# A change to a kernel

A Trainium2 kernel in raw Bass. Each change is traced through the code before it is run; then its result is given, and at the end why.

## The inputs

From the reference program:

~~~python
D_MODEL = 1024
BATCH = 1
SEQ = 1024
DEPTH = 1
MLA_HEADS = 8
MLA_NOPE = 64
MLA_ROPE = 32
MLA_V = 64
MLA_Q_RANK = 256
MLA_KV_RANK = 128
ROPE_THETA = 10000.0
DIFF_HEADS = 4
DIFF_HEAD_DIM = 64
DIFF_V = 2 * DIFF_HEAD_DIM
T5_BUCKETS = 32
T5_MAX_DIST = 128
N_EXPERTS = 32
TOP_K = 4
D_EXPERT = 1024
SWIGLU_LIMIT = 7.0
SWIGLU_ALPHA = 1.702
Q_BLOCK = 128
EXPERT_BLOCK = 128
NORM_EPS = 1e-5
NEG_INF = -1e30
OFF_KV = MLA_Q_RANK
OFF_DQ = OFF_KV + MLA_KV_RANK + MLA_ROPE
OFF_DK = OFF_DQ + DIFF_HEADS * 2 * DIFF_HEAD_DIM
OFF_DV = OFF_DK + DIFF_HEADS * 2 * DIFF_HEAD_DIM
OFF_GATE = OFF_DV + DIFF_HEADS * DIFF_V
IN_TOTAL = OFF_GATE + 2 * D_MODEL
IN_SPLITS = (OFF_KV, OFF_DQ, OFF_DK, OFF_DV, OFF_GATE)
kernel_name = "hybrid_mla_diffattn_t5_moe"
_drawn_inputs = setup_inputs
def setup_inputs(seed: int = 0) -> dict:
    key = jax.random.key(seed)
    ks = jax.random.split(key, 24)
    f32 = jnp.float32
    def nrm(k, shape, scale):
        return jax.random.normal(k, shape, f32) * scale
    mla_q_out = MLA_HEADS * (MLA_NOPE + MLA_ROPE)
    mla_kv_out = MLA_HEADS * (MLA_NOPE + MLA_V)
    x = jax.random.normal(ks[0], (BATCH, SEQ, D_MODEL), f32)
    offset = jax.random.randint(ks[1], (BATCH, 1), 0, 4096, dtype=jnp.int32)
    positions = (offset + jnp.arange(SEQ, dtype=jnp.int32)[None, :]).astype(jnp.int32)
    return {
        "x": x,
        "positions": positions,
        "norm_mix": 1.0 + nrm(ks[2], (DEPTH, D_MODEL), 0.02),
        "w_in": nrm(ks[3], (DEPTH, D_MODEL, IN_TOTAL), D_MODEL ** -0.5),
        "mla_q_norm": 1.0 + nrm(ks[4], (DEPTH, MLA_Q_RANK), 0.02),
        "w_q_b": nrm(ks[5], (DEPTH, MLA_Q_RANK, mla_q_out), MLA_Q_RANK ** -0.5),
        "mla_kv_norm": 1.0 + nrm(ks[6], (DEPTH, MLA_KV_RANK), 0.02),
        "w_kv_b": nrm(ks[7], (DEPTH, MLA_KV_RANK, mla_kv_out), MLA_KV_RANK ** -0.5),
        "diff_lambda": nrm(ks[8], (DEPTH, 4, DIFF_HEAD_DIM), 0.1),
        "diff_subln": 1.0 + nrm(ks[9], (DEPTH, DIFF_V), 0.02),
        "rel_bias": nrm(ks[10], (T5_BUCKETS, DIFF_HEADS), 0.5),
        "w_up_mla": nrm(ks[11], (DEPTH, MLA_HEADS * MLA_V, D_MODEL), (MLA_HEADS * MLA_V) ** -0.5),
        "w_up_diff": nrm(ks[12], (DEPTH, DIFF_HEADS * DIFF_V, D_MODEL), (DIFF_HEADS * DIFF_V) ** -0.5),
        "w_out": nrm(ks[13], (DEPTH, D_MODEL, D_MODEL), D_MODEL ** -0.5),
        "norm_ffn": 1.0 + nrm(ks[14], (DEPTH, D_MODEL), 0.02),
        "w_router": nrm(ks[15], (DEPTH, D_MODEL, N_EXPERTS), D_MODEL ** -0.5),
        "b_router": nrm(ks[16], (DEPTH, N_EXPERTS), 0.01),
        "w1": nrm(ks[17], (DEPTH, N_EXPERTS, D_MODEL, 2 * D_EXPERT), D_MODEL ** -0.5),
        "b1": nrm(ks[18], (DEPTH, N_EXPERTS, 2 * D_EXPERT), 0.02),
        "w2": nrm(ks[19], (DEPTH, N_EXPERTS, D_EXPERT, D_MODEL), D_EXPERT ** -0.5),
        "b2": nrm(ks[20], (DEPTH, N_EXPERTS, D_MODEL), 0.02),
        "norm_final": 1.0 + nrm(ks[21], (D_MODEL,), 0.02),
    }
def setup_inputs(seed=0):
    import zlib
    import numpy as np
    out = dict(_drawn_inputs(seed))
    spreads = {}
    factors = {'mla_q_norm': 4.626,
     'mla_kv_norm': 4.683,
     'b1': 16.43,
     'b2': 18.856,
     'norm_final': 20.755,
     'diff_subln': 16.491,
     'b_router': 3.928,
     'norm_ffn': 4.101}
    for name, (base, spread) in spreads.items():
        noise = np.random.default_rng([zlib.crc32(name.encode()), seed]).standard_normal(out[name].shape)
        drawn = base * np.exp(spread * noise) if base else spread * noise
        out[name] = __import__('jax').numpy.asarray(drawn.astype(out[name].dtype))
    for name, factor in factors.items():
        out[name] = (out[name] * factor).astype(out[name].dtype)
    return out
~~~

## The kernel

This version passes the check below. Parts that the changes do not touch are left out, as marked.

~~~python
from contextlib import ExitStack
import numpy as np
import concourse.bass as bass
from concourse import mybir
F32 = mybir.dt.float32
I32 = mybir.dt.int32
U32 = mybir.dt.uint32
ALU = mybir.AluOpType
ACT = mybir.ActivationFunctionType
AX = mybir.AxisListType.X
P = 128
SEQ = 1024
D = 1024
KT = D // P
TT = SEQ // P
HALF = 512
EPS = 1e-5
NEG = -1e30
MLA_HEADS, NOPE, ROPE, MLA_V = 8, 64, 32, 64
Q_RANK, KV_RANK = 256, 128
HEAD_QK = NOPE + ROPE
DIFF_HEADS, DIFF_DIM, DIFF_V = 4, 64, 128
# ... lines 23 to 32 left out
EXPERTS, TOP_K, D_EXP = 32, 4, 1024
FT = D_EXP // P
LIMIT, ALPHA = 7.0, 1.702
JOB = 256
JH = JOB // P
# ... lines 38 to 48 left out
R = 16384
RING_SLOT = 4096
# ... lines 51 to 86 left out
        self.x, self.positions, self.norm_mix, self.w_in = a["x"], a["positions"], a["norm_mix"], a["w_in"]
# ... lines 88 to 91 left out
        self.w1, self.b1, self.w2, self.b2, self.norm_final = a["w1"], a["b1"], a["w2"], a["b2"], a["norm_final"]
# ... lines 93 to 97 left out
        self.sem, self.count = sem, count
class Chain:
    def __init__(self, eng, sem, base=0):
        self.eng, self.sem, self.n = eng, sem, base
# ... lines 102 to 110 left out
def parts(g, scope, n, rows=8):
    g.parts = [scope.enter_context(g.nc.sbuf_tensor(f"parts{s}_{g.generation}", [P, rows * SEQ], mybir.dt.float32r)) for s in range(n)]
# ... lines 113 to 117 left out
    g.sem = lambda name: ctx.enter_context(nc.semaphore(name))
# ... lines 119 to 122 left out
    g.before = g.sb("before", [P, P])
# ... lines 124 to 136 left out
    g.job_expert, g.job_place, g.job_count = (g.sb(n, [P, JOBS + 2], I32) for n in ("job_expert", "job_place", "job_count"))
    g.entries, g.rows = g.sb("entries", [P, (JOBS + 2) * 2 * JH]), g.sb("rows", [P, 2 * JH], I32)
    g.w_in = [g.sem(f"w_in{s}") for s in range(RING_SLOTS)]
# ... lines 140 to 152 left out
def at(g, off, n):
    for tensor, start in zip(g.arena, SEGMENTS):
        if start <= off and off + n <= start + tensor.shape[1]:
            return tensor[:, off - start:off - start + n]
    raise ValueError("a region lies across segments of the arena")
def tiled(g, off, a, n):
    return at(g, off, a * n).rearrange("p (a n) -> p a n", a=a)
def bank(g, b, n=1):
    return g.banks[:, b * HALF:(b + n) * HALF]
DV_EARLY = 3
def stage_front(g, io):
# ... lines 164 to 175 left out
        g.sem(n) for n in ("projected", "lat_out", "lat_sq", "lat_sum", "lat_root", "lat_done"))
    row_made, row_out, row_moved, row_flipped, bias_made, bias_masked = (
        g.sem(n) for n in ("row_made", "row_out", "row_moved", "row_flipped", "bias_made", "bias_masked"))
    g.row_made, g.row_out = row_made, row_out
    value_made, value_out, angles, trig, steps = (
        g.sem(n) for n in ("value_made", "value_out", "angles", "trig", "latent_steps"))
# ... lines 182 to 188 left out
    rows = g.rope
# ... lines 190 to 198 left out
    toeplitz = nc.dram_tensor("bias_by_distance", (DIFF_HEADS, 384), F32).ap()
    with nc.Block() as block:
        @block.sync
        def _(sp):
# ... lines 203 to 216 left out
            for h in range(DIFF_HEADS):
                src = bass.AP(tensor=toeplitz.tensor, offset=h * 384, ap=[[1, P], [1, 256]])
# ... lines 219 to 331 left out
        def _(dve):
# ... lines 333 to 363 left out
            def argument(quarter, out):
                chain.step(nc.vector.tensor_scalar(turns_i, angle, 1.0 / turn, quarter, ALU.mult, ALU.add))
                chain.step(nc.vector.tensor_copy(turns, turns_i))
                src = angle
                for part in (part1, part2, part3):
                    chain.step(nc.vector.scalar_tensor_tensor(out=out, in0=turns, scalar=-float(part), in1=src, op0=ALU.mult, op1=ALU.add))
                    src = out
# ... lines 371 to 447 left out
def make_pair_biases(g, dve):
# ... lines 449 to 455 left out
    with dve.Fori(0, TT) as i:
# ... lines 457 to 460 left out
        for h in range(DIFF_HEADS):
            chain.step(nc.vector.tensor_scalar(v.acc, v.mask, v.rel[:, h:h + 1], None, ALU.add))
            for b, least in enumerate(thresholds()):
                col = b * DIFF_HEADS + h
# ... lines 465 to 474 left out
        for to, step, col, n in ((0, NOPE, 0, NOPE), (2 * NOPE, ROPE, NOPE, ROPE),
                                 (2 * NOPE + 2 * ROPE, ROPE, NOPE + half, half),
                                 (2 * NOPE + 2 * ROPE + half, ROPE, NOPE, half)):
# ... lines 478 to 505 left out
def stage_mla(g, io):
# ... lines 507 to 509 left out
        g.sem(n) for n in ("side_made", "side_taken", "q_rotated", "rot_steps"))
# ... lines 511 to 529 left out
    with nc.Block() as block:
# ... lines 531 to 693 left out
        def _(act):
            def attend(general):
                end, late_before = key_range(general)
                def side(n):
# ... lines 698 to 705 left out
                    for j in range(2):
                        src = unit_bank(n)[j * NOPE:(j + 1) * NOPE]
# ... lines 708 to 743 left out
def unit_plan(general):
    ahead = 4 if general else 2
    fill = [([], []) for u in range(DIFF_STEPS)]
    if general:
        for u in range(24):
            ks = [(4 + u // 2, 4 * (u % 2) + k) for k in range(4)]
# ... lines 750 to 775 left out
def stage_diff(g, io):
# ... lines 777 to 787 left out
    first, second = slice(0, DIFF_DIM), slice(DIFF_DIM, P)
# ... lines 789 to 793 left out
    with nc.Block() as block:
# ... lines 795 to 801 left out
        def _(pool):
            def bring_biases(general):
# ... lines 804 to 806 left out
                with pool.Fori(0, DIFF_HEADS) as h:
                    for i in range(TT):
                        pool.wait_ge(scored, HALVES * h + (2 * i + 1))
                        pool.sem_inc(g.carried, 1)
                        pool.dma_start(pair_bias[:, i % 2, :].unsqueeze(1), io.pair_bias.rearrange("h (i p) k -> p h i k", p=P)[:, bass.ds(h + 1, 1), i, :]).then_inc(g.general_dma, 16)
                        pool.wait_ge(g.general_dma, DIFF_BIASES_IN + 16 * (TT * h + (i + 1)))
                        pool.sem_inc(g.carried, 1)
# ... lines 814 to 886 left out
        def _(dve):
# ... lines 888 to 894 left out
            nc.vector.tensor_scalar(g.lam[:, 5:6], g.lam[:, 4:5], -LAMBDA_INIT, None, ALU.add).then_inc(lam_steps, 1)
            dve.wait_ge(lam_steps, 3)
            nc.vector.tensor_copy(g.lam[:, 6:7], g.lam[:, 5:6]).then_inc(y_out, 2)
            def attend(general):
                end, late_before = key_range(general)
                ahead, fill, done = unit_plan(general)
                def low(n):
                    h, kind, c = unit_of(n, general)
                    cols, src = slice(c * HALF, (c + 1) * HALF), unit_bank(n, general)
                    dve.wait_ge(hi_made, n + 1)
                    if kind == KEY:
                        k0, k1 = k_c[h % 2]
                        nc.vector.tensor_tensor(k_low[h % 2][0][first, cols], src[first], k0[first, cols], ALU.subtract)
                        nc.vector.tensor_tensor(k_low[h % 2][1][second, cols], src[second], k1[second, cols], ALU.subtract).then_inc(lo_made, 1)
# ... lines 909 to 913 left out
                def row_max(u):
                    h, i = divmod(u, TT)
                    keys, near = (end(i) + 1) * P, 0 if general else max(0, i - 1) * P
                    for c in range(2):
# ... lines 918 to 920 left out
                        if general:
                            dve.wait_ge(g.general_dma, DIFF_BIASES_IN + 16 * (u + 1))
                            nc.vector.tensor_tensor(sc, sc, pair_bias[:, i % 2, :], ALU.add).then_inc(biased, 1)
                        else:
                            nc.vector.tensor_tensor(sc[:, near:keys], sc[:, near:keys],
                                                    bias_t[:, h, 2 * P - (keys - near):2 * P], ALU.add).then_inc(biased, 1)
                        dve.wait_ge(biased, s + 1)
                        nc.vector.reduce_max(neg_max[:, s % HALVES:s % HALVES + 1], sc[:, 0:keys], AX, negate=True).then_inc(max_known, 1)
                def combine(u):
# ... lines 930 to 937 left out
                    nc.vector.scalar_tensor_tensor(out=prob[:, s, 0:keys], in0=prob[:, s + 1, 0:keys], scalar=share[:, i:i + 1],
                                                   in1=prob[:, s, 0:keys], op0=ALU.mult, op1=ALU.add).then_inc(combined, 1)
# ... lines 940 to 970 left out
        def _(act):
            nc.scalar.activation(g.lam[:, 2:4], g.lam[:, 0:2], ACT.Exp).then_inc(lam_steps, 1)
            def attend(general):
                end, late_before = key_range(general)
                ahead, fill, done = unit_plan(general)
                def high(n):
                    h, kind, c = unit_of(n, general)
                    cols, src = slice(c * HALF, (c + 1) * HALF), unit_bank(n, general)
# ... lines 979 to 1001 left out
                def copy_early(u):
                    keys = min(HALF, (end(u % TT) + 1) * P)
                    act.wait_ge(turned0, u + 1)
                    nc.scalar.activation(prob_t[:, u % 2, 0:keys], bank(g, 4)[:, 0:keys], ACT.Copy).then_inc(pt_act, 1)
# ... lines 1006 to 1026 left out
def stage_merge(g, io):
# ... lines 1028 to 1033 left out
    made, gated, scaled, merged = (g.sem("merge_" + n) for n in ("made", "gated", "scaled", "merged"))
# ... lines 1035 to 1041 left out
    w_in = io.w_in.rearrange("(k p) n -> p k n", p=P)
    w_um, w_ud = (a.rearrange("(k p) n -> p k n", p=P) for a in (io.w_up_mla, io.w_up_diff))
    with nc.Block() as block:
        @block.sync
        def _(sp):
            def load(f, s):
                for dst, src, col in zip(w[s], (w_in, w_in, w_um, w_ud), (OFF_GATE, OFF_GATE + D, 0, 0)):
                    sp.dma_start(dst, src[:, :, bass.ds(f * P + col, P)]).then_inc(w_tile[s], 16)
            load(0, 0)
            load(1, 1)
            with sp.Fori(1, KT // 2) as i:
                for s in range(2):
                    sp.wait_ge(made, 4 * i + 2 * s)
                    load(2 * i + s, s)
            sp.wait_ge(made, 2 * KT)
            sp.dma_start(at(g, W_OUT, OUT_FIRST * D).rearrange("p (k n) -> p k n", n=D), out_weights(io)[:, 0:OUT_FIRST, :]).then_inc(g.w_out_in[0], 16)
        @block.tensor
        def _(pe):
            for n in range(16):
                a, h = divmod(n, 2)
                src = y_m if a < 4 else y_d
# ... lines 1063 to 1071 left out
            pe.sem_inc(made, 2)
            with pe.Fori(0, KT // 2) as i:
                for s in range(2):
                    pe.wait_ge(w_tile[s], 64 * i + 64)
                    halves = [slice(h * HALF, (h + 1) * HALF) for h in range(2)]
# ... lines 1077 to 1084 left out
                    for h, cols in enumerate(halves):
# ... lines 1086 to 1090 left out
                        last.then_inc(made, 1)
        @block.scalar
        def _(act):
# ... lines 1094 to 1102 left out
            for k in range(KT):
                nc.scalar.activation(h_hi[:, k, :], ht[:, k, :], ACT.Copy).then_inc(h_hi_ready, 1)
            def high(s, rounds):
                act.wait_ge(w_tile[s], 64 * rounds + 64)
                nc.scalar.activation(w_parts[:, s, 0], at(g, W_MERGE + 3072 * s, 2 * SEQ).rearrange("p (b k n) -> p b k n", b=2, k=KT),
                                     ACT.Copy).then_inc(w_hi_ready, 1)
            def gates(i, last):
                for s in range(2):
                    if not (last and s == 1):
                        act.wait_ge(made, 4 * i + 2 * s + 2)
                        high(1 - s, i + s)
                    for u in (2 * s, 2 * s + 1):
                        act.wait_ge(made, 4 * i + u + 3)
# ... lines 1116 to 1122 left out
        def _(dve):
            dve.sem_inc(merged, 2)
# ... lines 1125 to 1147 left out
            def merge(i, last):
                for s in range(2):
                    if not (last and s == 1):
                        low(2 * i + s + 1, 1 - s)
                    for h in range(2):
# ... lines 1153 to 1157 left out
                        nc.vector.tensor_tensor(out[:, bass.ds(2 * i + s, 1), h * HALF:(h + 1) * HALF], gate[:, 2 * h, :],
                                                gate[:, 2 * h + 1, :], ALU.add).then_inc(merged, 1)
# ... lines 1160 to 1180 left out
def stage_out(g, io):
# ... lines 1182 to 1187 left out
    made, added, squared, rooted, normed, turned, h2t_ready, scored, biased, chosen = (
        g.sem("out_" + n) for n in ("made", "added", "squared", "rooted", "normed", "turned", "h2t_ready", "scored", "biased", "chosen"))
# ... lines 1190 to 1218 left out
    before, perm = at(g, ORDER + 256, JOBS)[0:JOBS], at(g, ORDER + 320, JOBS)[0:JOBS]
    rank_of, key_of = at(g, ORDER + 384, 1)[0:JOBS], at(g, ORDER + 400, 1)[0:JOBS]
    code_of = at(g, ORDER + 448, P)[0:JOBS]
    with nc.Block() as block:
        @block.sync
        def _(sp):
# ... lines 1225 to 1238 left out
            for dst, src in ((at(g, B_IN + 2 * D_EXP, D)[0:EXPERTS], io.b2), (at(g, B_IN, 2 * D_EXP)[0:EXPERTS], io.b1)):
                sp.dma_start(dst, src).then_inc(g.bias_in, 16)
# ... lines 1241 to 1244 left out
        def _(pool):
# ... lines 1246 to 1278 left out
            pool.dma_start(first, io.lists[0:JOB, :].rearrange("(h p) c -> p h c", p=P)).then_inc(g.ent_in, 16)
            pool.wait_ge(g.ent_in, 16)
            nc.gpsimd.tensor_copy(g.rows[:, 0:JH], first.bitcast(I32)[:, :, 0]).then_inc(g.rows_known, 1)
# ... lines 1282 to 1284 left out
        def _(pe):
            def project(t):
# ... lines 1287 to 1294 left out
                last.then_inc(made, 1)
# ... lines 1296 to 1343 left out
            for t in range(TT):
# ... lines 1345 to 1351 left out
                if t == 6:
                    pe.wait_ge(keyed.sem, keyed.count + 1)
                    nc.tensor.transpose(bank(g, 3)[0:JOBS, 0:P], key, g.ident[:, :])
                    nc.tensor.transpose(bank(g, 3)[0:JOBS, P:2 * P], code, g.ident[:, :]).then_inc(counted, 1)
            pe.wait_ge(keyed.sem, keyed.count + 2)
            nc.tensor.matmul(bank(g, 0)[:, 0:JOBS], code_of, perm, start=True, stop=True).then_inc(counted, 1)
        @block.scalar
        def _(act):
# ... lines 1360 to 1375 left out
            nc.scalar.activation(gates_t, bank(g, 2, 2)[0:EXPERTS], ACT.Copy).then_inc(gates_out, 1)
            for t in range(TT):
                act.wait_ge(bias_made, t + 1)
                nc.scalar.activation(x2[:, t, :], bank(g, 4 + 2 * (t % 2), 2), ACT.Copy).then_inc(based, 1)
        @block.vector
        def _(dve):
            chain = g.chain = Chain(dve, chain_s)
            def add(t):
# ... lines 1384 to 1387 left out
                dve.wait_ge(made, t + 1)
                dve.wait_ge(x_in[s], 16 * (t // 2) + 16)
                nc.vector.tensor_tensor(x2[:, t, :], bank(g, 2 * s, 2), x[:, s, :], ALU.add).then_inc(added, 1)
# ... lines 1391 to 1394 left out
            def copy(t):
                dve.wait_ge(turned, t + 1)
                nc.vector.tensor_tensor(h2t[:, t % 2], bank(g, 4, 2).rearrange("p (k t) -> p k t", k=KT),
                                        g.gain_ffn[:, :].unsqueeze(2).broadcast_to([P, KT, P]), ALU.mult).then_inc(h2t_ready, 1)
            def choose(t):
                dve.wait_ge(scored, t + 1)
                nc.vector.tensor_tensor(logits[:, t, :], bank(g, 6)[:, 0:EXPERTS], b_r, ALU.add).then_inc(biased, 1)
# ... lines 1402 to 1406 left out
            def member_of(t):
# ... lines 1408 to 1415 left out
                nc.vector.tensor_tensor(earlier[:, t + 1, :], earlier[:, t, :], member[:, t, :], ALU.add).then_inc(ranked, 1)
# ... lines 1417 to 1496 left out
            nc.vector.scalar_tensor_tensor(out=code, in0=place_f, scalar=float(CODE), in1=code, op0=ALU.mult, op1=ALU.add).then_inc(keyed.sem, 1)
            dve.wait_ge(keyed.sem, keyed.count + 1)
            dve.wait_ge(bias_turned, 1)
            src = bank(g, 2)[:, :].rearrange("p (f e) -> p e f", e=EXPERTS)
            chain.step(nc.vector.tensor_copy(b1_t[:, :, 0:FT], src[:, :, 0:FT]))
            chain.step(nc.vector.tensor_scalar(b1_t[:, :, FT:], src[:, :, FT:], 1.0, None, ALU.add))
# ... lines 1503 to 1505 left out
            chain.step(nc.vector.tensor_scalar(before, key[0:JOBS], key_of, None, ALU.is_gt))
            chain.step(nc.vector.reduce_sum(rank_of, before, AX))
            nc.vector.tensor_scalar(perm, job_id[0:JOBS], rank_of, None, ALU.is_equal).then_inc(keyed.sem, 1)
            dve.wait_ge(counted, 3)
            chain.step(nc.vector.tensor_copy(code, bank(g, 0)[:, 0:JOBS]))
            chain.step(nc.vector.tensor_scalar(g.job_place[:, 0:JOBS], code, 1.0 / CODE, -0.5 * MOST / CODE, ALU.mult, ALU.add))
            chain.step(nc.vector.tensor_scalar(g.job_expert[:, 0:JOBS], code, 1.0 / (CODE * LIST // JOB),
                                               -0.5 * (1 - 1.0 * (CODE - MOST) * JOB / (CODE * LIST)), ALU.mult, ALU.add))
# ... lines 1514 to 1528 stand in the diff
        eng.dma_start(w2[slot - 4].unsqueeze(1), src[:, bass.ds(expert, 1), :, col:col + HALF]).then_inc(g.w_in[slot], 16)
FEW = 16
W1_PIECES, W2_PIECES = 16, 8
USES = W1_PIECES // 2 + W2_PIECES - 2
def gather_rows(g, io, pool, halves):
    xg = tiled(g, XG, JH, D)
    for h in range(JH):
        rows = P if h < halves else FEW
        pool.indirect_dma_start(out=xg[0:rows, h, :], out_offset=None, in_=io.h2,
                                in_offset=bass.IndirectOffsetOnAxis(ap=g.rows[0:rows, h:h + 1], axis=0),
                                bounds_check=ROWS - 1, oob_is_err=True).then_inc(g.gathered, 16)
class Closing:
    def __init__(self, g):
        self.x, self.y, self.gain = tiled(g, R, TT, D), tiled(g, R + TT * D, TT, D), at(g, XG, D)
# ... lines 1543 to 1546 left out
def stage_experts(g, io):
# ... lines 1548 to 1550 left out
    yg_free = g.sem("moe_yg_free")
    made, g_ready, l_ready, s_ready, gs_ready, act_ready = (
        g.sem("moe_" + n) for n in ("made", "g_ready", "l_ready", "s_ready", "gs_ready", "act_ready"))
    y_made, yg_dve, yg_act = (g.sem("moe_" + n) for n in ("y_made", "yg_dve", "yg_act"))
    act_hi_ready, act_lo_ready, w_hi_ready, w_lo_ready, piece_used = (
        g.sem("moe_" + n) for n in ("act_hi_ready", "act_lo_ready", "w_hi_ready", "w_lo_ready", "piece_used"))
    w1, w2 = weight_slots(g)
    xg, yg = tiled(g, XG, JH, D), tiled(g, YG, JH, D)
    xt, act_t = tiled(g, XT, KT, JOB), tiled(g, ACT_T, FT, JOB)
    glu, sig, lin = (tiled(g, EG + n * HALF, 2, JOB) for n in range(3))
    low_sums, low_added = at(g, EG, D)[0:P // 2], Since(g.row_made, 3)
    act_hi, act_lo, x_hi, x_lo = (g.parts[0][:, n * KT * JOB:(n + 1) * KT * JOB].rearrange("p (k t) -> p k t", k=KT) for n in range(4))
    PIECE = 2 * HALF
# ... lines 1564 to 1570 stand in the diff
    ent = g.entries[:, :].rearrange("p (n h c) -> p n h c", h=JH, c=2)
    b1_t = tiled(g, B1_T, EXPERTS, 2 * FT)
    rows_in, rows_out = (g.rows[:, JH * s:JH * (s + 1)] for s in range(2))
    weight = lambda n, h: g.entries[:, bass.ds(2 * JH * n + (2 * h + 1), 1)]
    entries = io.lists.rearrange("(n h p) c -> p n h c", p=P, h=JH)
    x2 = tiled(g, X2, TT, D)
    end = Closing(g)
    with nc.Block() as block:
        @block.sync
        def _(sp):
            sp.wait_ge(gathered, 32)
            for slot in (2, 3):
                load_weights(g, io, sp, 0, slot)
            sp.wait_ge(scattered, 16 * TT)
            for slot in (4, 5):
                load_weights(g, io, sp, 0, slot)
            total = sp.value_load(g.total[0:1, 0:1], min_val=EXPERTS, max_val=JOBS)
            with sp.Fori(1, JOBS) as n:
                with sp.If(total > n):
# ... lines 1590 to 1596 stand in the diff
                with sp.Else():
                    sp.nop()
            sp.wait_ge(x_turned, 4 * total + 4)
            sp.dma_start(end.gain, io.norm_final.partition_broadcast(P)).then_inc(end.gain_in, 16)
            sp.wait_ge(scattered, 32 * total + 16 * TT)
            for t in range(TT):
                sp.dma_start(end.x[:, t, :], io.acc[t * P:(t + 1) * P, :]).then_inc(end.rows_in[t // 2], 16)
            for t in range(TT):
                sp.wait_ge(end.normed, TT + t + 1)
# ... lines 1606 to 1608 left out
        def _(pool):
            def load_entries(n):
                place = pool.value_load(g.job_place[0:1, bass.ds(n, 1)], min_val=0, max_val=EXPERTS * LIST // JOB - 1)
                pool.dma_start(ent[:, bass.ds(n, 1)], entries[:, bass.ds(place, 1)]).then_inc(ent_in, 16)
            def find_rows(n, seen):
                nc.gpsimd.tensor_copy(rows_in, ent.bitcast(I32)[:, bass.ds(n, 1), :, 0]).then_inc(rows_known, 1)
                pool.wait_ge(rows_known, seen)
                pool.sem_inc(g.carried, 1)
            def scatter(halves):
                for h in range(JH):
                    rows = P if h < halves else FEW
# ... lines 1620 to 1622 left out
            def by_halves(n, step):
                count = pool.value_load(g.job_count[0:1, bass.ds(n, 1)], min_val=0, max_val=SEQ)
# ... lines 1625 to 1628 left out
            pool.sem_inc(yg_free, 1)
# ... lines 1630 to 1637 left out
            with pool.Fori(0, JOBS) as n:
                with pool.If(total > n):
# ... lines 1640 to 1644 left out
                    pool.wait_ge(yg_dve, 2 * n + 4)
                    pool.wait_ge(yg_act, 2 * n + 4)
                    nc.gpsimd.tensor_copy(rows_out, ent.bitcast(I32)[:, bass.ds(n, 1), :, 0]).then_inc(rows_known, 1)
                    pool.wait_ge(rows_known, 2 * n + 3)
                    pool.sem_inc(g.carried, 1)
                    by_halves(n, scatter)
                    pool.wait_ge(scattered, 32 * n + (16 * TT + 32))
                    pool.sem_inc(yg_free, 1)
                with pool.Else():
                    pool.nop()
            pool.wait_ge(ent_in, 16 * total + 32)
        @block.tensor
        def _(pe):
            def turn_x(halves):
                for k in range(KT):
                    for h in range(halves):
                        last = nc.tensor.transpose(bank(g, 4 + k // 2)[:, (k % 2) * JOB + h * P:(k % 2) * JOB + (h + 1) * P],
                                                   xg[:, h, k * P:(k + 1) * P], g.ident[:, :])
                    if k % 2 == 1:
                        last.then_inc(x_turned, 1)
# ... lines 1665 to 1671 stand in the diff
                for a in range(2):
                    p = 4 * c + 2 * s + a
                    pe.wait_ge(v_lo_ready.sem, W1_PIECES * n + (v_lo_ready.count + p + 1))
                    for k in range(KT):
                        for y, x in ((0, x_hi), (0, x_lo), (1, x_hi)):
                            last = nc.tensor.matmul(bank(g, 2 * (c % 2) + s)[:, a * JOB:(a + 1) * JOB], first_part[p][:, y, k, :], x[:, k, :],
                                                    start=(k == 0 and y == 0 and x is x_hi), stop=(k == KT - 1 and y == 1))
# ... lines 1679 to 1740 stand in the diff
            if p % 2 == 0:
                eng.wait_ge(slot_used.sem, USES * n + (slot_used.count + p // 2 + 1))
            else:
                eng.wait_ge(made, 8 * n + (p + 1) // 2)
        def second_free(eng, n, q):
            if q % 4 < 3:
                eng.wait_ge(slot_used.sem, USES * n + (slot_used.count + W1_PIECES // 2 + 3 * (q // 4) + q % 4 + 1))
            else:
                eng.wait_ge(y_made, 4 * n + (2 * (q // 4) + 2))
        @block.scalar
        def _(act):
            def take_x(n, wide):
# ... lines 1753 to 1761 left out
                for k in range(KT // 2, KT):
                    if k % 2 == 0:
                        act.wait_ge(x_turned, 4 * n + k // 2 + 1)
                    nc.scalar.activation(xt[:, k, 0:P], bank(g, 4 + k // 2)[:, (k % 2) * JOB:(k % 2) * JOB + P], ACT.Copy,
                                         scale=g.gain_ffn[:, k:k + 1]).then_inc(xt_act, 1)
            def high(n, q, wide):
                if q % 4 == 0:
                    act.wait_ge(g.w_in[4 + q // 4], 16 * n + 16)
                if wide and q < 4:
                    first_free(act, n, W1_PIECES + q - 4)
                if wide and q >= 4:
                    second_free(act, n, q - 4)
                if not wide and q >= 6:
# ... lines 1775 to 1782 stand in the diff
            def job(n, wide, count, next_count):
                def split(i):
                    if i < W1_PIECES:
                        first_high(n, i)
                    else:
                        high(n, i - W1_PIECES, True)
                w = JOB if wide else P
                if wide:
                    first_high(n, 3)
                for c in range(4):
# ... lines 1793 to 1800 left out
                    nc.scalar.activation(act_hi[:, 2 * c:2 * c + 2, 0:w], act_t[:, 2 * c:2 * c + 2, 0:w], ACT.Copy).then_inc(act_hi_ready, 1)
# ... lines 1802 to 1813 left out
                def next_high():
                    with act.If(next_count > P):
                        for p in range(3):
                            second_free(act, n, p + 4)
                            first_high(n + 1, p)
                    with act.Else():
                        act.nop()
                def whole(halves):
                    act.wait_ge(yg_free, n + 1)
                    for h in range(halves):
# ... lines 1824 to 1830 stand in the diff
                    whole(2)
                with act.Else():
                    act.wait_ge(y_made, 4 * n + 2)
                    nc.scalar.activation(low_sums[:, 0:HALF], bank(g, 1)[P // 2:P], ACT.Copy)
                    next_high()
                    whole(1)
                    act.wait_ge(y_made, 4 * n + 4)
                    nc.scalar.activation(low_sums[:, HALF:], bank(g, 3)[P // 2:P], ACT.Copy).then_inc(yg_act, 1)
            act.sem_inc(yg_act, 2)
# ... lines 1840 to 1843 left out
            total = act.value_load(g.total[0:1, 0:1], min_val=EXPERTS, max_val=JOBS)
            with act.Fori(0, JOBS) as n:
                with act.If(total > n):
                    count = act.value_load(g.job_count[0:1, bass.ds(n, 1)], min_val=0, max_val=SEQ)
                    next_count = act.value_load(g.job_count[0:1, bass.ds(n + 1, 1)], min_val=0, max_val=SEQ)
# ... lines 1849 to 1861 left out
        def _(dve):
            def take_x(n, wide):
# ... lines 1864 to 1872 left out
                for b in range(2):
                    dve.wait_ge(x_turned, 4 * n + b + 1)
                    nc.vector.tensor_tensor(xt[:, 2 * b:2 * b + 2, 0:P], bank(g, 4 + b).rearrange("p (k t) -> p k t", k=2)[:, :, 0:P],
                                            g.gain_ffn[:, 2 * b:2 * b + 2].unsqueeze(2).broadcast_to([P, 2, P]), ALU.mult).then_inc(xt_dve, 1)
# ... lines 1877 to 1880 left out
            def first_low(n, p):
                dve.wait_ge(v_hi_ready.sem, W1_PIECES * n + (v_hi_ready.count + p + 1))
                nc.vector.tensor_tensor(first_part[p][:, 1], first_of(p), first_part[p][:, 0], ALU.subtract).then_inc(v_lo_ready.sem, 1)
            def job(n, wide, count, next_count, expert):
# ... lines 1885 to 1892 left out
                for c in range(4):
# ... lines 1894 to 1896 left out
                    for s, (dst, ready, limit) in enumerate(((glu, g_ready, LIMIT), (lin, l_ready, LIMIT + 1.0))):
                        dve.wait_ge(made, 8 * n + 2 * c + s + 1)
                        for a in range(2):
                            nc.vector.tensor_scalar(dst[:, a, 0:w], bank(g, 2 * (c % 2) + s)[:, a * JOB:a * JOB + w],
                                                    b1_t[:, bass.ds(expert, 1), s * FT + 2 * c + a], limit, ALU.add, ALU.min).then_inc(ready, 1)
# ... lines 1902 to 1910 left out
                    fs = slice(2 * c, 2 * c + 2)
                    def low_act(out, cols):
                        dve.wait_ge(act_hi_ready, 4 * n + c + 1)
                        return nc.vector.tensor_tensor(out, act_t[:, fs, cols], act_hi[:, fs, cols], ALU.subtract)
                    if wide:
                        with dve.If(count > MID):
                            low_act(act_lo[:, fs, 0:JOB], slice(0, JOB)).then_inc(act_lo_ready, 1)
                        with dve.Else():
# ... lines 1919 to 1925 stand in the diff
                if wide:
                    with dve.If(next_count > P):
                        take_x(n + 1, True)
                    with dve.Else():
                        take_x(n + 1, False)
                else:
                    take_x(n + 1, False)
                for q in range(4 if wide else 6, 8):
                    low(n, q, wide)
                def next_low():
                    with dve.If(next_count > P):
# ... lines 1937 to 1940 left out
                def whole(halves):
                    dve.wait_ge(yg_free, n + 1)
                    for h in range(halves):
                        dve.wait_ge(y_made, 4 * n + (1 + h if wide else 2))
                        nc.vector.tensor_scalar(yg[:, h, 0:HALF], bank(g, h), weight(n, h), None, ALU.mult).then_inc(yg_dve, 1 if wide else 2)
                if wide:
                    with dve.If(count > MID):
                        whole(2)
                        dve.sem_inc(low_added.sem, 2)
                        next_low()
                    with dve.Else():
                        whole(1)
                        next_low()
                        dve.wait_ge(yg_act, 2 * n + 4)
                        upper = slice(0, P // 2)
                        for c in range(2):
                            last = nc.vector.tensor_tensor(low_sums[:, c * HALF:(c + 1) * HALF], low_sums[:, c * HALF:(c + 1) * HALF],
                                                           bank(g, 1 + 2 * c)[upper], ALU.add)
                        last.then_inc(low_added.sem, 1)
                        dve.wait_ge(low_added.sem, 2 * n + (low_added.count + 1))
                        nc.vector.tensor_scalar(yg[upper, 1, :], low_sums, weight(n, 1)[upper], None, ALU.mult).then_inc(yg_dve, 1)
# ... lines 1962 to 1969 stand in the diff
            for p in range(1, 3):
                first_low(0, p)
            total = dve.value_load(g.total[0:1, 0:1], min_val=EXPERTS, max_val=JOBS)
            with dve.Fori(0, JOBS) as n:
                with dve.If(total > n):
                    expert = dve.value_load(g.job_expert[0:1, bass.ds(n, 1)], min_val=0, max_val=EXPERTS - 1)
                    count = dve.value_load(g.job_count[0:1, bass.ds(n, 1)], min_val=0, max_val=SEQ)
                    next_count = dve.value_load(g.job_count[0:1, bass.ds(n + 1, 1)], min_val=0, max_val=SEQ)
                    with dve.If(count > P):
                        job(n, True, count, next_count, expert)
                    with dve.Else():
                        job(n, False, count, next_count, expert)
                with dve.Else():
# ... lines 1983 to 2039 left out
~~~

## The check

Each version is built for the chip and then run in the instruction-level simulator with its race detector on. The run must end, and the outputs must be finite and agree with the reference within bounds. A version can fail by a data race, a semaphore race, a deadlock, NaN or inf, wrong values, a read of memory that it has not written, or a refusal by the build. The simulator fills memory that was never written with NaN and refuses most reads of bytes that still belong to an earlier tile. The race detector takes semaphore waits and drains, with what follows from them, as order. Queue order serves between TensorE's matmuls and transposes, except in the row-tile case below; on another engine it does not order a compute instruction's write after an earlier compute instruction's read, whatever the distance. It also counts as data races, when nothing orders them, two engines on one PSUM bank and 32-partition quadrant, reads included; two matmuls from different row tiles of one tiling mode into one bank and quadrant; and two Pool instructions in which different Q7 cores both read or both write the same 16 partitions, the cores being counted from each operand's start partition. A wait on an engine's compute instruction covers its earlier compute instructions. Most reads of SBUF or PSUM bytes last written under another tensor's name are refused, padding included.

## Change 1, to the kernel above

~~~diff
--- before.py
+++ after.py
@@ -1514,15 +1514,15 @@
             chain.step(nc.vector.tensor_copy(place_f, g.job_place[:, 0:JOBS]))
             chain.step(nc.vector.scalar_tensor_tensor(out=g.job_count[:, 0:JOBS], in0=place_f, scalar=-float(CODE), in1=code, op0=ALU.mult, op1=ALU.add))
 def weight_slots(g):
-    return ([at(g, R + c * RING_SLOT, RING_SLOT).rearrange("p (s k n) -> p s k n", s=2, k=KT) for c in range(4)],
+    return ([tiled(g, R + c * RING_SLOT, KT, HALF) for c in range(4)],
             [tiled(g, R + (4 + c) * RING_SLOT, FT, HALF) for c in range(2)])
 def load_weights(g, io, eng, expert, slot):
     w1, w2 = weight_slots(g)
     if slot < 4:
         src = io.w1.rearrange("e (k p) n -> p e k n", p=P)
-        for s in range(2):
-            col = s * D_EXP + slot * 2 * P
-            eng.dma_start(w1[slot][:, s].unsqueeze(1), src[:, bass.ds(expert, 1), :, col:col + 2 * P]).then_inc(g.w_in[slot], 16)
+        col = slot % 2 * D_EXP + slot // 2 * HALF
+        for ks in (slice(0, KT // 2), slice(KT // 2, KT)):
+            eng.dma_start(w1[slot][:, ks].unsqueeze(1), src[:, bass.ds(expert, 1), ks, col:col + HALF]).then_inc(g.w_in[slot], 16)
     else:
         src = io.w2.rearrange("e (k p) n -> p e k n", p=P)
         col = (slot - 4) * HALF
@@ -1564,7 +1564,8 @@
     slots = [g.parts[1][:, 2 * PIECE * s:2 * PIECE * (s + 1)] for s in range(4)]
     narrow_slots = slots + [g.parts[0][:, (2 + n) * KT * JOB:(3 + n) * KT * JOB] for n in range(2)]
     first_part = [slots[p % 4].rearrange("p (s k n) -> p s k n", s=2, k=KT) for p in range(W1_PIECES)]
-    first_of = lambda p: w1[p // 4][:, p // 2 % 2, :, p % 2 * P:(p % 2 + 1) * P]
+    w1_cols = lambda c, s, a: w1[2 * (c // 2) + s][:, :, (c % 2 * 2 + a) * P:(c % 2 * 2 + a + 1) * P]
+    first_of = lambda p: w1_cols(p // 4, p // 2 % 2, p % 2)
     second_part = lambda q, wide: (slots[q % 4] if wide else narrow_slots[q % 6]).rearrange("p (s f n) -> p s f n", s=2, f=2)
     piece_of = lambda q: w2[q // 4][:, 2 * (q % 4):2 * (q % 4) + 2, :]
     v_hi_ready, v_lo_ready, slot_used = Since(g.filled, 6), Since(g.shaped, 4), Since(g.row_out, 1)
@@ -1590,7 +1591,7 @@
                     expert = sp.value_load(g.job_expert[0:1, bass.ds(n, 1)], min_val=0, max_val=EXPERTS - 1)
                     for c in range(6):
                         if c < 4:
-                            sp.wait_ge(made, 8 * n + (2 * c - 6))
+                            sp.wait_ge(made, 8 * n + (4 * (c // 2) + c % 2 - 5))
                         else:
                             sp.wait_ge(w_lo_ready, 8 * n + (4 * c - 20))
                         load_weights(g, io, sp, expert, c)
@@ -1665,7 +1666,7 @@
             def first_narrow(n, c, s):
                 for a in range(2):
                     for k in range(KT):
-                        last = nc.tensor.matmul(bank(g, 2 * (c % 2) + s)[:, a * JOB:a * JOB + P], w1[c][:, s, k, a * P:(a + 1) * P],
+                        last = nc.tensor.matmul(bank(g, 2 * (c % 2) + s)[:, a * JOB:a * JOB + P], w1_cols(c, s, a)[:, k, :],
                                                 xt[:, k, 0:P], start=(k == 0), stop=(k == KT - 1))
                 last.then_inc(made, 1)
             def first_wide(n, c, s):
@@ -1679,62 +1680,76 @@
                     if a == 0:
                         last.then_inc(slot_used.sem, 1)
                 last.then_inc(made, 1)
-            def job(n, wide, count, next_count):
+            def job(n, wide, count):
                 pe.wait_ge(xt_dve, 2 * n + 2)
                 pe.wait_ge(xt_act, 4 * n + 4)
                 for c in range(4):
-                    pe.wait_ge(g.w_in[c], 32 * n + 32)
                     if c >= 2:
                         pe.wait_ge(act_ready, 4 * n + (c - 1))
                     for s in range(2):
+                        if c % 2 == 0:
+                            pe.wait_ge(g.w_in[c + s], 32 * n + 32)
                         if c < 2:
                             pe.wait_ge((yg_dve, yg_act)[c], 2 * n + (s + 1))
                         (first_wide if wide else first_narrow)(n, c, s)
                 pe.wait_ge(gathered, 32 * n + 64)
-                with pe.If(next_count > P):
-                    turn_x(2)
-                with pe.Else():
+                if wide:
+                    next_count = pe.value_load(g.job_count[0:1, bass.ds(n + 1, 1)], min_val=0, max_val=SEQ)
+                    with pe.If(next_count > P):
+                        turn_x(2)
+                    with pe.Else():
+                        turn_x(1)
+                else:
                     turn_x(1)
                 halves = 2 if wide else 1
                 if wide:
                     pe.sem_inc(piece_used, 2)
                 pe.wait_ge(act_lo_ready, 4 * n + 3)
+                def second(c, h, q, x, y):
+                    for a in range(2):
+                        f = 2 * (q % 4) + a
+                        last = nc.tensor.matmul(bank(g, 2 * c + h), x[:, f, h * P:(h + 1) * P], second_part(q, wide)[:, y, a, :],
+                                                start=(f == 0 and x is act_hi and y == 0), stop=(f == FT - 1 and x is act_hi and y == 1))
+                    return last
                 for c in range(2):
                     for q in range(4 * c, 4 * c + 4):
                         pe.wait_ge(w_lo_ready, 8 * n + (q + 1))
                         if q == 3:
                             pe.wait_ge(act_lo_ready, 4 * n + 4)
-                        def second(h, x, y):
-                            for a in range(2):
-                                f = 2 * (q % 4) + a
-                                last = nc.tensor.matmul(bank(g, 2 * c + h), x[:, f, h * P:(h + 1) * P], second_part(q, wide)[:, y, a, :],
-                                                        start=(f == 0 and x is act_hi and y == 0), stop=(f == FT - 1 and x is act_hi and y == 1))
-                            return last
+                        if not wide:
+                            if q % 4 == 3:
+                                with pe.If(count > P // 2):
+                                    for r in range(4 * c, 4 * c + 4):
+                                        second(c, 0, r, act_lo, 0)
+                            second(c, 0, q, act_hi, 0)
+                            last = second(c, 0, q, act_hi, 1)
+                            if q % 4 == 3:
+                                last.then_inc(y_made, 2)
+                                if c == 0:
+                                    pe.sem_inc(piece_used, 2)
+                            continue
                         for h in range(halves):
-                            second(h, act_hi, 0)
+                            second(c, h, q, act_hi, 0)
                             if h == 0:
-                                second(h, act_lo, 0)
+                                second(c, h, q, act_lo, 0)
                             else:
                                 with pe.If(count > MID):
-                                    second(h, act_lo, 0)
-                            last = second(h, act_hi, 1)
+                                    second(c, h, q, act_lo, 0)
+                            last = second(c, h, q, act_hi, 1)
                             if q % 4 == 3:
-                                last.then_inc(y_made, 3 - halves)
-                            elif wide and h == 1:
+                                last.then_inc(y_made, 1)
+                            elif h == 1:
                                 last.then_inc(slot_used.sem, 1)
-                            elif not wide and q < 2:
-                                last.then_inc(piece_used, 1)
             pe.wait_ge(gathered, 32)
             turn_x(2)
             total = pe.value_load(g.total[0:1, 0:1], min_val=EXPERTS, max_val=JOBS)
             with nc.Fori(0, JOBS, engines=[mybir.EngineType.PE], hint_back_edge=True) as n:
                 with pe.If(total > n):
                     count = pe.value_load(g.job_count[0:1, bass.ds(n, 1)], min_val=0, max_val=SEQ)
-                    next_count = pe.value_load(g.job_count[0:1, bass.ds(n + 1, 1)], min_val=0, max_val=SEQ)
                     with pe.If(count > P):
-                        job(n, True, count, next_count)
+                        job(n, True, count)
                     with pe.Else():
-                        job(n, False, count, next_count)
+                        job(n, False, count)
                 with pe.Else():
                     pe.nop()
         def first_free(eng, n, p):
@@ -1775,8 +1790,8 @@
                     act.wait_ge(piece_used, 2 * n + (q - 5))
                 nc.scalar.activation(second_part(q, wide)[:, 0], piece_of(q), ACT.Copy).then_inc(w_hi_ready, 1)
             def first_high(n, p):
-                if p % 4 == 0:
-                    act.wait_ge(g.w_in[p // 4], 32 * n + 32)
+                if p % 8 in (0, 2):
+                    act.wait_ge(g.w_in[p // 8 * 2 + p % 8 // 2], 32 * n + 32)
                 if p >= 4:
                     first_free(act, n, p - 4)
                 nc.scalar.activation(first_part[p][:, 0], first_of(p), ACT.Copy).then_inc(v_hi_ready.sem, 1)
@@ -1824,7 +1839,12 @@
                         act.wait_ge(y_made, 4 * n + (3 + h if wide else 4))
                         nc.scalar.activation(yg[:, h, HALF:], bank(g, 2 + h), ACT.Copy, scale=weight(n, h)).then_inc(yg_act, 1 if wide else 2)
                 if not wide:
-                    whole(1)
+                    with act.If(count > P // 2):
+                        whole(1)
+                    with act.Else():
+                        for c in range(2):
+                            act.wait_ge(y_made, 4 * n + (2 * c + 2))
+                            nc.scalar.activation(low_sums[:, c * HALF:(c + 1) * HALF], bank(g, 2 * c)[P // 2:P], ACT.Copy).then_inc(yg_act, 1)
                     return
                 with act.If(count > MID):
                     next_high()
@@ -1919,7 +1939,10 @@
                             low_act(act_lo[:, fs, 0:P], slice(0, P))
                             low_act(act_hi[:, fs, MID:JOB], slice(P, MID)).then_inc(act_lo_ready, 1)
                     else:
-                        low_act(act_lo[:, fs, 0:P], slice(0, P)).then_inc(act_lo_ready, 1)
+                        with dve.If(count > P // 2):
+                            low_act(act_lo[:, fs, 0:P], slice(0, P)).then_inc(act_lo_ready, 1)
+                        with dve.Else():
+                            low_act(act_hi[:, fs, P // 2:P], slice(0, P // 2)).then_inc(act_lo_ready, 1)
                     if not wide and c < 3:
                         low(n, 2 * c, False)
                         low(n, 2 * c + 1, False)
@@ -1962,8 +1985,21 @@
                         dve.wait_ge(yg_dve, 2 * n + 4)
                         dve.sem_inc(low_added.sem, 1)
                 else:
-                    whole(1)
-                    dve.sem_inc(low_added.sem, 2)
+                    with dve.If(count > P // 2):
+                        whole(1)
+                        dve.sem_inc(low_added.sem, 2)
+                    with dve.Else():
+                        rows = slice(0, P // 2)
+                        dve.wait_ge(yg_act, 2 * n + 3)
+                        nc.vector.tensor_tensor(low_sums[:, 0:HALF], low_sums[:, 0:HALF], bank(g, 0)[rows], ALU.add).then_inc(yg_dve, 1)
+                        dve.wait_ge(yg_act, 2 * n + 4)
+                        nc.vector.tensor_tensor(low_sums[:, HALF:], low_sums[:, HALF:], bank(g, 2)[rows], ALU.add).then_inc(low_added.sem, 1)
+                        dve.wait_ge(yg_free, n + 1)
+                        dve.wait_ge(yg_dve, 2 * n + 3)
+                        dve.wait_ge(low_added.sem, 2 * n + (low_added.count + 1))
+                        nc.vector.tensor_scalar(yg[rows, 0, :], low_sums, weight(n, 0)[rows], None, ALU.mult).then_inc(yg_dve, 1)
+                        dve.wait_ge(yg_dve, 2 * n + 4)
+                        dve.sem_inc(low_added.sem, 1)
             dve.sem_inc(yg_dve, 2)
             first_low(0, 0)
             take_x(0, True)
~~~

### Trace

1. Hunks in order.
- `weight_slots`, `load_weights`: w1 slot becomes `[P, 8, 512]`; slot gives s = slot%2 and column half slot//2; two k-half DMAs on `g.w_in[slot]`.
- `w1_cols`, `first_of`: new indexing of those slots.
- SP: new `made` thresholds before a reload.
- `first_narrow`: reads `w1_cols`.
- PE `job`: w_in waits move; `next_count` is loaded only when wide; narrow second product defers act_lo to q%4==3 under `count > 64`; `piece_used` now comes from `pe.sem_inc(piece_used, 2)`.
- ACT `first_high`: waits w_in at p%8 in (0, 2).
- ACT narrow tail: for count <= 64, copies upper halves of banks 0 and 2 to `low_sums`.
- DVE: act low parts go to `act_hi[..., 64:128]` for count <= 64.
- DVE narrow tail: sums, then scales to `yg[0:64, 0]`; uses yg_dve, low_added, yg_free.

2. Are columns the same? Old: s*1024 + c*256 + a*128. New: slot 2*(c//2)+s begins at s*1024 + (c//2)*512, plus (c%2*2+a)*128. For c=0: a*128. For c=1: 256+a*128 in slot s. For c=3, s=1: slot 3, 1024+512+256+a*128. They agree. Slot bytes are the same 4096 columns, and two DMAs still give 32 per job. The destination `[P,1,4,512]` matches the source.

3. Are reloads early? `made` rises 8 per job: (c,s) gives 2c+s+1. Slot 0 is last used at c=1,s=0 (3), slot 1 at 4, slot 2 at 7, slot 3 at 8. For job n-1 these are 8n-5, 8n-4, 8n-1, 8n; the formula gives -5, -4, -1, 0. ACT and DVE also read the slots in wide jobs, but `first_wide` waits v_lo_ready for p, whose `first_low` waited v_hi_ready. Closed by that chain.

4. Are first reads after the load? PE: c=0 waits w_in[0], w_in[1] at s=0,1; c=2 waits w_in[2], w_in[3]; c=1 and 3 reuse them. ACT: p=0 gives w_in[0], p=2 w_in[1], p=8 w_in[2], p=10 w_in[3], all at 32n+32. p=4..7 use slots 0 and 1 again. `first_high(n, 3)` follows p=2. DVE follows v_hi_ready. No cycle arises: slots 0 and 1 for n need `made` 8n-5 and 8n-4, reached before job n-1's later work.

5. `next_count` only when wide: narrow goes to `turn_x(1)`. Does a narrow job ever precede a wide one? DVE already does `take_x(n + 1, False)` for narrow, so x for a narrow successor needs only half 0. Consistent.

6. Narrow arithmetic. At c=0: q=0 starts bank 0 with act_hi,y=0,f=0; q=1,2 add; at q=3 with count > 64, r=0..3 add act_lo*w_hi; then act_hi at q=3, with stop at f=7,y=1. For c=1 the bank is 2, with slots 4,5,0,1. Start flags occur once per bank. For count <= 64, DVE waits act_hi_ready and writes lows to columns 64..127, read from columns 0..63: disjoint. Bank rows 64..127 are then the low product, and the sum is rows 0..63 plus 64..127. Correct. PE waits act_lo_ready 4n+3, and 4n+4 before f=6,7.

7. The tail with count <= 64, n generic. ACT after y_made 4n+2 writes low_sums left, yg_act 2n+3; after 4n+4 the right, 2n+4. EG's glu and sig reads in this job end before act_lo_ready 4n+4, hence before y_made. DVE waits 2n+3, adds bank 0 rows (yg_dve 2n+3), waits 2n+4, adds bank 2 (low_added +1), waits both, scales (yg_dve 2n+4), waits, increments low_added: two per job, as the count needs. One PSUM input per op; DVE's partitions start at 0.

8. Is bank 2 released too early, since PE in job n+1 at c=1,s=0 waits only yg_act 2n+3? Before it, c=0,s=1 waited yg_dve 2n+4, which follows low_added and yg_act 2n+4. Closed. Bank 0 needs yg_dve 2n+3, which follows both readers. Rows 64..127 of `yg[:,0]` stay stale; `scatter` already sends FEW rows of an unwritten half for narrow jobs, so padding destinations tolerate stale values.

9. `piece_used`. ACT, narrow q=6 and 7: `act.wait_ge(piece_used, 2 * n + (q - 5))`, then writes `second_part(q)[:, 0]`, narrow slots 0 and 1. DVE's `low` follows with [:,1]. Formerly `last.then_inc(piece_used, 1)` sat on the matmul of q=0 and q=1 themselves. Now the last matmul of q=3 carries `then_inc(y_made, 2)`, and `pe.sem_inc(piece_used, 2)` stands behind it with no wait. Does this increment show that the reads of slots 0 and 1 are complete? The Trainium skill's PSUM page says semaphore ops run on the sequencer, which waits only for dispatch of earlier instructions; an increment on a trailing sequencer instruction is not a completion signal, and must sit on the matmul or on a drain.

10. Concrete case, n a narrow job with count > 64: PE queues the r=0 act_lo matmul reading slot 0, r=1 reading slot 1, r=2, r=3, then q=3's four; the queue holds 64. The sequencer then raises piece_used by 2 to 2n+2. ACT passes 2n+1 and writes slot 0 over the act_lo read. With count <= 64 the q=0,1 reads have the same weak link.

11. Can another wait close it? ACT's printed y_made waits are in the tail. The lines between the c loop and the tail that place `high(n, 6)` are left out. The working `sem_inc` line of yg_free after `scattered` has a wait in front; the wide `piece_used` one is only balance. One doubt remains: the check says a wait on an engine's compute instruction covers its earlier compute instructions and that queue order serves between TensorE's matmuls and transposes, so a detector that counts the increment as one of these would accept it.

12. Weighing: layout, thresholds, banks and tail close. No cycle appears: PE q=4,5 use slots 4,5, and high 6 needs only c=0 finished. The single open point is slots 0 and 1 written by ACT after an increment that does not stand for completion. The likeliest failure is a data race there; passing remains quite possible if the detector orders that increment behind the matmuls.

Verdict before the run: it fails with a data race (chance of passing: 48 in 100).

### Result

The version failed with a data race.

~~~text
RaceCondition: Single-core race (core 0)
WRITE(parts1_7) without proper synchronization with prior op READ(parts1_7) which is PE instruction #8820, but this WRITE is only synchronized with PE instructions through #8807.
Prior Instruction I-14432 :  PE Matmult out=[dt.float32@banks_set:[[4096, 128], [1, 512]]] in=[dt.float32r@parts1_7_set:[[8192, 128], [1, 512]], dt.float32r@parts0_7_set+2048:[[8192, 128], [1, 128]]] start_tensor_calc=False stop_tensor_calc=False tile_size=(128, 128) tile_position=(0, 0) 
Current Instruction I-14848 : ACT Activation wait:S[moe_piece_used]>=R[Activation_tmp_14845] out=[dt.float32r@parts1_7_set:[[8192, 128], [1, 1024]]] in=[dt.float32@arena3_5_set+6144:[[8192, 128], [1, 1024]], 0, 1, 0] func=ActivationFunctionType.Copy  update:S[moe_w_hi_ready]++1
~~~

## Trying a fix

Steps 9 and 10 found this fault. PE #8820, I-14432, is the `act_lo` read (`parts0_7_set+2048`) of slot 0 in `parts1_7`; ACT I-14848, waiting on `moe_piece_used`, overwrites it, ordered only through PE #8807. The increment must sit on a later matmul.

~~~diff
--- before.py
+++ after.py
@@ -1722,10 +1722,10 @@
                                     for r in range(4 * c, 4 * c + 4):
                                         second(c, 0, r, act_lo, 0)
-                            second(c, 0, q, act_hi, 0)
+                            last = second(c, 0, q, act_hi, 0)
+                            if q == 3:
+                                last.then_inc(piece_used, 2)
                             last = second(c, 0, q, act_hi, 1)
                             if q % 4 == 3:
                                 last.then_inc(y_made, 2)
-                                if c == 0:
-                                    pe.sem_inc(piece_used, 2)
                             continue
                         for h in range(halves):
~~~

The increment now completes with a q=3 matmul behind every read of slots 0 and 1, including the conditional `act_lo` reads, so ACT's wait covers them. The count stays two per job, and `y_made` keeps its own matmul. No new PE wait is added, so a cycle is unlikely. The remaining risk is a second fault hidden by the first, in the branch for at most 64 rows or its stale `yg` rows; the trace closes its semaphores and banks. Chance of passing: 84 in 100.

The patched version passed the check.

The run confirms the repair under the check; the patched version was not run on a chip. It cures the fault and gives up nothing of the change, though with `count <= 64` the release could ride on the q = 1 matmul. "every read of slots 0 and 1" is true only for c = 0: q = 6 and 7 read them later. "must sit on a later matmul" is too strong: the increment could also be put on a drain issued after those reads.

## Why change 1 failed

The deciding rule is the Trainium skill's PSUM page: an increment signals completion when it is attached to the producing instruction or to a drain. Before the change, `last.then_inc(piece_used, 1)` on the last matmuls of q = 0 and q = 1 gave that, because each slot's `act_lo` read preceded it. On a chip (not run) ACT could overwrite weights that PE has yet to stream, giving wrong values.

The trace in hindsight. The forecast was right, with the right cause. Step 9 decided it by setting the old increment on the matmuls beside the new unattached one; step 10 named the very pair of accesses.

The reload thresholds of step 3 recount to -5, -4, -1, 0, and the two increments per job in step 10 to 2n+2.

The result settles step 11's doubt: the detector does not accept a `pe.sem_inc` that stands behind neither a drain nor a wait for their completion as proof that earlier matmuls ended. Step 8's remark on stale rows of `yg[:,0]` rested partly on left-out scatter lines; the patched version passes with the same tail. Where `high(n, 6)` is called also stays unprinted.

To carry over. When a change moves a buffer's last TensorE read or replaces `then_inc` on a matmul by a bare `pe.sem_inc`, check that the increment which frees the buffer still shows that the last read is complete: it rides on that matmul or a later one, or on a drain after it, or stands behind a wait for such a completion.
